# A change to a kernel

A Trainium2 kernel in Tile for eight cores. Each change is traced through the code before it is run; then its result is given, and at the end why.

## The inputs

From the reference program:

~~~python
D_MODEL = 1024
BATCH = 1
SEQ = 1024
DEPTH = 1
N_MEM = 256
EPS = 1e-6
NEG_INF = -1e30
D_FF = 2816
N_HEADS_A = 8
D_QK = 64
D_V = 64
Q_LORA = 256
KV_LORA = 256
N_IDX = 4
D_IDX = 64
TOPK_MAX = 256
Q_BLOCK = 128
CONV_CH = 512
CONV_WIDTH = 31
N_HEADS_M = 4
D_HEAD_M = 128
N_BRANCH = 3
SPLITS = (Q_LORA, KV_LORA, D_IDX, N_IDX, 2 * CONV_CH, N_HEADS_M * D_HEAD_M, N_BRANCH * D_MODEL)
D_IN = sum(SPLITS)
kernel_name = "hybrid_dsa_conformer_memory_block"
_drawn_inputs = setup_float32
def setup_float32(seed: int = 0) -> dict:
    key = jax.random.key(0)
    ks = iter(jax.random.split(key, 40))
    def dense(shape, fan_in):
        return jax.random.normal(next(ks), (DEPTH,) + shape, jnp.float32) * (fan_in ** -0.5)
    def gain(n):
        return 1.0 + 0.02 * jax.random.normal(next(ks), (DEPTH, n), jnp.float32)
    def bias(n):
        return 0.02 * jax.random.normal(next(ks), (DEPTH, n), jnp.float32)
    x = jax.random.normal(next(ks), (BATCH, SEQ, D_MODEL), jnp.float32)
    mem = jax.random.normal(next(ks), (BATCH, N_MEM, D_MODEL), jnp.float32)
    return {
        "x": x, "mem": mem,
        "ffn1_pre_g": gain(D_MODEL), "ffn1_post_g": gain(D_MODEL),
        "ffn1_w_gu": dense((D_MODEL, 2 * D_FF), D_MODEL), "ffn1_w_down": dense((D_FF, D_MODEL), D_FF),
        "mix_pre_g": gain(D_MODEL), "mix_post_g": gain(D_MODEL),
        "w_in": dense((D_MODEL, D_IN), D_MODEL),
        "q_norm_g": gain(Q_LORA), "kv_norm_g": gain(KV_LORA),
        "w_uq": dense((Q_LORA, N_HEADS_A * D_QK), Q_LORA),
        "w_uk": dense((KV_LORA, N_HEADS_A, D_QK), KV_LORA),
        "w_uv": dense((KV_LORA, N_HEADS_A, D_V), KV_LORA),
        "w_idx_q": dense((Q_LORA, N_IDX * D_IDX), Q_LORA),
        "idx_ln_g": gain(D_IDX), "idx_ln_b": bias(D_IDX),
        "w_dsa_o": dense((N_HEADS_A * D_V, D_MODEL), N_HEADS_A * D_V),
        "w_dw": dense((CONV_WIDTH, CONV_CH), CONV_WIDTH), "b_dw": bias(CONV_CH),
        "conv_ln_g": gain(CONV_CH), "conv_ln_b": bias(CONV_CH),
        "w_conv_out": dense((CONV_CH, D_MODEL), CONV_CH),
        "mem_norm_g": gain(D_MODEL),
        "w_mem_kv": dense((D_MODEL, 2 * N_HEADS_M * D_HEAD_M), D_MODEL),
        "w_mem_o": dense((N_HEADS_M * D_HEAD_M, D_MODEL), N_HEADS_M * D_HEAD_M),
        "w_out": dense((D_MODEL, D_MODEL), D_MODEL),
        "ffn2_pre_g": gain(D_MODEL), "ffn2_post_g": gain(D_MODEL),
        "ffn2_w_gu": dense((D_MODEL, 2 * D_FF), D_MODEL), "ffn2_w_down": dense((D_FF, D_MODEL), D_FF),
    }
def setup_float32(seed=0):
    import zlib
    import numpy as np
    out = dict(_drawn_inputs(seed))
    spreads = {}
    factors = {'ffn1_pre_g': 2.982,
     'ffn1_post_g': 4.151,
     'mix_post_g': 11.235,
     'q_norm_g': 4.911,
     'kv_norm_g': 8.0,
     'idx_ln_g': 5.5,
     'idx_ln_b': 5.389,
     'conv_ln_g': 29.592,
     'conv_ln_b': 34.56,
     'mem_norm_g': 8.0,
     'ffn2_pre_g': 23.153,
     'ffn2_post_g': 33.824,
     'b_dw': 5.812}
    for name, (base, spread) in spreads.items():
        noise = np.random.default_rng([zlib.crc32(name.encode()), seed]).standard_normal(out[name].shape)
        drawn = base * np.exp(spread * noise) if base else spread * noise
        out[name] = __import__('jax').numpy.asarray(drawn.astype(out[name].dtype))
    for name, factor in factors.items():
        out[name] = (out[name] * factor).astype(out[name].dtype)
    return out
def setup_inputs():
    return {k: jnp.asarray(v).astype(jnp.bfloat16) for k, v in setup_float32(0).items()}
~~~

## The kernel

This version passes the check below.

~~~python
from contextlib import ExitStack
import concourse.bass as bass
import concourse.tile as tile
from concourse import mybir
from concourse.masks import make_identity
from concourse.libnrt import PhysicalAddress, get_dma_mask_from_physical, logical_to_physical_core_id
from concourse.kernels.custom_comms.operand import DstId, remote_transfer
F32 = mybir.dt.float32
BF = mybir.dt.bfloat16
FH = mybir.dt.float16
I16 = mybir.dt.int16
U16 = mybir.dt.uint16
ACT = mybir.ActivationFunctionType
ALU = mybir.AluOpType
AX = mybir.AxisListType
GROUPS = [list(range(8))]
W_SLOTS = 9
EPS = 1e-6
BIG = float(2.0 ** 100)
TOPK = 256
def routes(arm, ranks, per):
    base = arm.logical - arm.logical % 8
    phys = {r: logical_to_physical_core_id(base + r, arm.node_id_4, trn_type="TRN2") for r in ranks}
    mask = {r: get_dma_mask_from_physical(arm.pa.phys, phys[r]) for r in ranks}
    taken, found = 0, []
    for r in sorted(ranks, key=lambda r: bin(mask[r]).count("1")):
        free = [e for e in range(16) if (mask[r] & ~taken) >> e & 1][:per]
        assert len(free) == per
        m = sum(1 << e for e in free)
        taken |= m
        found.append((r, phys[r], m))
    return found
def input_shard_spec():
    return {"w_mem_kv": (None, None, ("core_a", "core_b", "hbm"))}
def kernel(tc, ins, outs):
    nc = tc.nc
    out = outs[0]
    pid = nc.partition_id()
    with ExitStack() as ctx:
        P = lambda name, bufs=1, **kw: ctx.enter_context(tc.tile_pool(name=name, bufs=bufs, **kw))
        const = P("const")
        wpool = P("w", bufs=W_SLOTS)
        work = P("work")
        ps2 = P("ps2", bufs=1, space=bass.MemoryType.PSUM)
        convp = P("convp")
        ctx.enter_context(tc.manual_schedule())
        body(tc, nc, ins, out, pid, const, wpool, work, ps2, convp)
def body(tc, nc, ins, out, pid, const, wpool, work, ps2, convp):
    mm = nc.tensor.matmul
    def psA():
        return ps2.tile([128, 512], F32, name="psA", tag="A", bufs=2)
    def psB():
        return ps2.tile([128, 1024], F32, name="psB", tag="B", bufs=2)
    def psC(dt=F32, n=512):
        return ps2.tile([128, n], dt, name="psC", tag="C", bufs=2)
    def wk(shape, dt, name, tag=None, bufs=1):
        return work.tile(shape, dt, name=name, tag=tag or name, bufs=bufs)
    def sends_to(cc, arm, targets, per, sem, src, dst):
        out_ = []
        for r, phys, engines in routes(arm, targets, per):
            pa = PhysicalAddress.from_phys(phys)
            out_.append(remote_transfer(dst_ids=[DstId(rid=pa.rid, pnc=pa.pnc)], dma_engine_mask=engines,
                                        remote_sem=sem.sem, src=src, dst=dst))
        return out_
    def send(i, arr, src):
        for arm in tc.SwitchCoreId([mybir.EngineType.Pool]):
            T["cc"].remote_dma_fused(sends_to(T["cc"], arm, range(8), 2, T["cc"].sems[i], src, arr[:, arm.logical % 8, :]))
    def send_shift(i, arr, src):
        n = src.shape[-1]
        for arm in tc.SwitchCoreId([mybir.EngineType.Pool]):
            me, todo = arm.logical % 8, []
            for r, phys, engines in routes(arm, range(8), 2):
                pa = PhysicalAddress.from_phys(phys)
                off = 1 if r < me else 0
                todo.append(remote_transfer(dst_ids=[DstId(rid=pa.rid, pnc=pa.pnc)], dma_engine_mask=engines,
                                            remote_sem=T["cc"].sems[i].sem, src=src, dst=arr[:, (r - me) % 8, off:off + n]))
            T["cc"].remote_dma_fused(todo)
    def send_bc(i, arr, src):
        T["cc"].remote_dma_broadcast_einops(arr, src, remote_sem=T["cc"].sems[i], repeat="R p f -> S p R f")
    def arrive(i, arr):
        T["cc"].wait_inc(T["cc"].sems[i], 16, acquire=[arr])
    xb = wk([128, 1024], BF, "xb", "t1")
    nc.sync.dma_start(out=xb[:], in_=ins["x"][0].rearrange("(p r) d -> r p d", r=8)[bass.ds(pid, 1)].squeeze(0))
    def row_load(name, eng):
        t = wk([128, 1024], BF, "r_" + name, "grow", 4)
        eng.dma_start(out=t[:], in_=ins[name][0].partition_broadcast(128))
        return t
    g_f1 = row_load("ffn1_pre_g", nc.scalar)
    mhalf = const.tile([128, 1], F32, name="mhalf")
    nc.vector.memset(mhalf[:], -0.5)
    warm = const.tile([128, 1], F32, name="warm")
    nc.scalar.activation(warm[:], mhalf[:], ACT.Square)
    ident = const.tile([128, 128], BF, name="ident")
    make_identity(nc, ident[:])
    idh = const.tile([128, 128], FH, name="idh")
    nc.vector.tensor_copy(idh[:], ident[:])
    ones = const.tile([1, 128], BF, name="ones")
    nc.vector.memset(ones[:], 1.0)
    memb = wk([128, 2, 1024], BF, "memb", "z1")
    def keep_warm(n):
        z = psC()
        for i in range(n):
            mm(z[:], lhsT=ident[:], rhs=ident[:].unsqueeze(1).to_broadcast([128, 4, 128]), start=True, stop=True)
    keep_warm(14)
    def wtile():
        t = wpool.tile([128, 2048], BF, name="wt", tag="wt")
        return t[:]
    def w_cols(src, c0, n, t=None):
        t = wtile() if t is None else t
        v = t[:, :8 * n].rearrange("p (k n) -> p k n", k=8)
        nc.sync.dma_start(out=v, in_=src[:, c0:c0 + n].rearrange("(k p) n -> p k n", p=128))
        return v
    def w_rows(src, k0, t=None):
        t = wtile() if t is None else t
        v = t.rearrange("p (k n) -> p k n", k=2)
        nc.sync.dma_start(out=v, in_=src[k0 * 128:(k0 + 2) * 128, :].rearrange("(k p) n -> p k n", p=128))
        return v
    HALF = [slice(0, 512), slice(512, 1024)]
    def rpow(ss, add, more=None):
        m = wk([128, 1], F32, "rm", "rsm", 4)
        if more is None:
            nc.vector.tensor_scalar(m[:], ss, add, None, ALU.add)
        else:
            nc.vector.scalar_tensor_tensor(m[:], ss, add, more, ALU.add, ALU.add)
        r = wk([128, 1], F32, "rr", "rsr", 8)
        nc.gpsimd.tensor_tensor(r[:], m[:], mhalf[:], ALU.pow)
        return r
    def sumsq(src, n):
        junk = wk([128, 1024], BF, "sqj", "sqa")
        ss = wk([128, 1], F32, "ss", "ss", 8)
        nc.scalar.activation(junk[:, :n], src, ACT.Square, accum_out=ss[:])
        return ss
    def transpose8(src, dst, engs):
        for i, e in enumerate(engs):
            tp = psC(FH, 1024)
            tv = tp[:, 0:512].rearrange("p (k n) -> p k n", k=4)
            for k in range(4):
                nc.tensor.transpose(tv[:, k, :], src[:, (4 * i + k) * 128:(4 * i + k + 1) * 128], idh[:])
            if e == "v":
                nc.vector.tensor_copy(dst[:, 4 * i:4 * i + 4, :], tv)
            else:
                nc.scalar.copy(dst[:, 4 * i:4 * i + 4, :], tv)
    def pre_norm(x, g, name, two):
        ss = [wk([128, 1], F32, "ss", "ss", 8) for n in range(2)]
        junk = wk([128, 1024], BF, "sqj", "sqa")
        xg = wk([128, 1024], F32, "xg", "big")
        for n in range(2):
            nc.scalar.activation(junk[:, HALF[n]], x[:, HALF[n]], ACT.Square, accum_out=ss[n][:])
        for n in range(2):
            nc.vector.scalar_tensor_tensor(xg[:, HALF[n]], x[:, HALF[n]], 32.0, g[:, HALF[n]], ALU.mult, ALU.mult)
            if n == 0:
                r = rpow(ss[0][:], 1024.0 * EPS, ss[1][:])
        hi = wk([128, 1024], FH, "hi", "xn")
        nc.vector.tensor_scalar(hi[:, HALF[0]], xg[:, HALF[0]], r[:], None, ALU.mult)
        nc.scalar.activation(hi[:, HALF[1]], xg[:, HALF[1]], ACT.Copy, scale=r[:])
        hT = wk([128, 8, 128], FH, name, "hT")
        transpose8(hi, hT, "va")
        if not two:
            return [hT], None
        lo = wk([128, 1024], FH, "lo", "xl")
        lT = wk([128, 8, 128], FH, name + "l", "lT")
        for n in range(2):
            nc.vector.scalar_tensor_tensor(lo[:, HALF[n]], xg[:, HALF[n]], r[:], hi[:, HALF[n]], ALU.mult, ALU.subtract)
        return [hT, lT], lambda: transpose8(lo, lT, "va")
    def ffn(hts, low, w_gu, w_down, places={}, hooks={}):
        acc = [psA() for n in range(2)]
        pend = []
        def down(i, hh, wd):
            order = [(s, n) for n in range(2) for s in range(2)] if i == 10 else [(s, n) for s in range(2) for n in range(2)]
            for s, n in order:
                mm(acc[n][:], lhsT=hh[:, s, :], rhs=wd[:, s, HALF[n]], start=(i == 0 and s == 0), stop=(i == 10 and s == 1))
        for i in range(11):
            wg = w_cols(w_gu, i * 256, 256, places.get(3 * i))
            wu = w_cols(w_gu, 2816 + i * 256, 256, places.get(3 * i + 1))
            wd = w_rows(w_down, 2 * i, places.get(3 * i + 2))
            gu = ps2.tile([128, 4, 128], F32, name="gu", tag="B", bufs=2)
            nh = len(hts)
            order = [(s, a) for s in range(4) for a in range(nh)]
            for s, a in order:
                if i == 0 and nh == 2 and (s, a) == (0, 1):
                    low()
                w = (wg, wg, wu, wu)[s]
                nk = 6 if a else 8
                for k in range(nk):
                    mm(gu[:, s, :], lhsT=w[:, k, (s % 2) * 128:(s % 2 + 1) * 128], rhs=hts[a][:, k, :],
                       start=(k == 0 and a == 0), stop=(k == nk - 1 and a == nh - 1))
            th = wk([128, 2, 128], F32, "th", "th", 2)
            nc.scalar.activation(th[:], gu[:, 0:2, :], ACT.Tanh, scale=0.5)
            ga = wk([128, 2, 128], F32, "ga", "ga", 2)
            nc.vector.scalar_tensor_tensor(ga[:], th[:], 1.0, gu[:, 0:2, :], ALU.add, ALU.mult)
            hh = wk([128, 2, 128], FH, "hh", "hh", 3)
            nc.vector.tensor_tensor(hh[:], ga[:], gu[:, 2:4, :], ALU.mult)
            pend.append((i, hh, wd))
            if i >= 1:
                down(*pend.pop(0))
            for f in hooks.get(i, ()):
                f()
        down(*pend.pop(0))
        return acc
    def post_norm(acc, x, gp, ysc, osc, out_t):
        ss = [wk([128, 1], F32, "ss", "ss", 8) for n in range(2)]
        junk = wk([128, 1024], BF, "sqj", "sqa")
        t = wk([128, 1024], F32, "pt", "pt")
        for n in range(2):
            nc.scalar.activation(junk[:, HALF[n]], acc[n][:], ACT.Square, accum_out=ss[n][:])
        for n in range(2):
            nc.vector.scalar_tensor_tensor(t[:, HALF[n]], acc[n][:], 32.0 * osc, gp[:, HALF[n]], ALU.mult, ALU.mult)
            if n == 0:
                r = rpow(ss[0][:], 1024.0 * EPS * ysc * ysc, ss[1][:])
        for o, sl in out_t:
            nc.vector.scalar_tensor_tensor(o, t[:, sl], r[:], x[:, sl], ALU.mult, ALU.add)
    def halves(t):
        return [(t[:, HALF[n]], HALF[n]) for n in range(2)]
    hts, low = pre_norm(xb, g_f1, "hT1", True)
    T = {}
    gathers = ExitStack()
    def loads_r():
        T["rows"] = wk([1, 3, 1024], BF, "rows", "gt")
        for i, name in enumerate(("mem_norm_g", "ffn1_post_g", "mix_pre_g")):
            nc.sync.dma_start(out=T["rows"][:, i, :], in_=ins[name][:])
    def row_bcast(i, key):
        T[key] = wk([128, 1024], BF, key, "grow", 4)
        for n in range(2):
            z = psC()
            mm(z[:], lhsT=ones[:], rhs=T["rows"][:, i, HALF[n]], start=True, stop=True)
            nc.scalar.copy(T[key][:, HALF[n]], z[:])
    def loads_m():
        nc.sync.dma_start(out=memb[:], in_=ins["mem"][0].rearrange("(t p) d -> p t d", p=128))
    def loads_a():
        T["wmk"] = wk([128, 8, 128], BF, "wmk", "pm")
        nc.sync.dma_start(out=T["wmk"][:], in_=ins["w_mem_kv"][0].rearrange("(k p) n -> p k n", p=128))
        T["wdw"] = wk([32, 512], BF, "wdw_n")
        nc.sync.dma_start(out=T["wdw"][:31, :], in_=ins["w_dw"][0])
        T["b_dw"] = const.tile([1, 512], BF, name="b_dw")
        nc.sync.dma_start(out=T["b_dw"][:], in_=ins["b_dw"][:])
    def loads_b():
        T["sm_g"] = const.tile([128, 640], BF, name="sm_g")
        for name, c0, n in (("q_norm_g", 0, 256), ("kv_norm_g", 256, 256), ("idx_ln_g", 512, 64), ("idx_ln_b", 576, 64)):
            nc.sync.dma_start(out=T["sm_g"][:, c0:c0 + n], in_=ins[name][0].partition_broadcast(128))
    def loads_c():
        T["wiq"] = const.tile([128, 2, 4, 2, 64], BF, name="wiq")
        for hh in range(2):
            for k in range(2):
                nc.sync.dma_start(out=T["wiq"][:, k, :, hh, :], in_=ins["w_idx_q"][0][k * 128:(k + 1) * 128].rearrange("p (h d) -> p h d", h=4))
        T["wuq"] = const.tile([128, 2, 512], BF, name="wuq")
        nc.sync.dma_start(out=T["wuq"][:], in_=ins["w_uq"][0].rearrange("(k p) n -> p k n", p=128))
    def loads_d():
        T["wuk_n"] = wk([128, 2, 512], BF, "wuk_n", "pmT")
        nc.sync.dma_start(out=T["wuk_n"][:], in_=ins["w_uk"][0].rearrange("(k p) h d -> p k (h d)", p=128))
    def loads_e():
        for hh in range(2):
            for k in range(2):
                nc.sync.dma_start(
                    out=T["wuv"][:, k].rearrange("p (t two) n -> p t two n", two=2)[:, :, hh, hh * 64:(hh + 1) * 64],
                    in_=ins["w_uv"][0].rearrange("(k p) (t two) d -> p k t two d", p=128, two=2)[:, k, :, hh])
    def mem_norm(t):
        if t == 0:
            T["memT"] = wk([128, 8, 256], FH, "memT", "z2")
        ss = sumsq(memb[:, t, :], 1024)
        r = rpow(ss[:], 1024.0 * EPS)
        m1 = wk([128, 1024], F32, "m1", "rl")
        nc.vector.scalar_tensor_tensor(m1[:], memb[:, t, :], 32.0, T["g_mem"][:], ALU.mult, ALU.mult)
        mn = wk([128, 1024], FH, "mn", ("mn", "sqj")[t])
        nc.vector.tensor_scalar(mn[:], m1[:], r[:], None, ALU.mult)
        T["mn%d" % t] = mn
    def mem_t(t):
        transpose8(T["mn%d" % t], T["memT"][:, :, t * 128:(t + 1) * 128], "aa")
    def mem_kv():
        mkp = psC()
        for k in range(8):
            mm(mkp[:, :256], lhsT=T["wmk"][:, k, :], rhs=T["memT"][:, k, :], start=(k == 0), stop=(k == 7))
        T["mk_mine"] = wk([128, 256], FH, "mk_mine")
        nc.scalar.copy(T["mk_mine"][:], mkp[:, :256])
        mk_all, k_all = wk([128, 8, 256], FH, "mk_all"), wk([128, 8, 128], FH, "k_all")
        kv_all, u_all = wk([128, 8, 256], FH, "kv_all"), wk([128, 8, 532], FH, "u_all", "u")
        T["mk_all"], T["k_all"], T["kv_all"], T["u_all"] = mk_all, k_all, kv_all, u_all
        T["cc"] = gathers.enter_context(tc.collective(replica_groups=GROUPS, shared_outs=[mk_all[:], k_all[:], kv_all[:], u_all[:]],
                                                      sems=4, stream="in"))
        send_bc(0, mk_all[:], T["mk_mine"][:])
        arrive(0, mk_all[:])
    def mem_v():
        T["vmp"] = ps2.tile([128, 2, 4, 128], FH, name="vmp", tag="B", bufs=2)
        for m in range(2):
            for h in range(4):
                nc.tensor.transpose(T["vmp"][:, m, h, :], T["mk_all"][:, 4 + h, m * 128:(m + 1) * 128], idh[:])
    def conv_taps():
        wshp = psC()
        for ct in range(4):
            mm(wshp[:, ct * 31:(ct + 1) * 31], lhsT=T["wdw"][:31, ct * 128:(ct + 1) * 128], rhs=ident[:31, :31], start=True, stop=True)
        T["wsh"] = const.tile([128, 4, 31], F32, name="wsh")
        nc.vector.tensor_scalar(T["wsh"][:], wshp[:, :124].rearrange("p (c m) -> p c m", c=4), 0.5, None, ALU.mult)
    def conv_diag(i0, i1):
        if i0 == 0:
            T["diag"] = convp.tile([128, 4, 31, 128], BF, name="diag", tag="diag")
        for i in range(i0, i1):
            ct, m = divmod(i, 31)
            if i % 4 == 3:
                nc.scalar.activation(T["diag"][:, ct, m, :], ident[:], ACT.Copy, scale=T["wsh"][:, ct, m:m + 1])
            else:
                nc.vector.tensor_scalar(T["diag"][:, ct, m, :], ident[:], T["wsh"][:, ct, m:m + 1], None, ALU.mult)
    def uk_transposed():
        ukp = psC(BF, 1024)[:].rearrange("p (t c) -> p t c", t=4)
        for t in range(4):
            for k in range(2):
                nc.tensor.transpose(ukp[:, t, k * 128:(k + 1) * 128], T["wuk_n"][:, k, t * 128:(t + 1) * 128], ident[:])
        wukT = const.tile([128, 4, 256], BF, name="wukT")
        nc.scalar.copy(wukT[:], ukp)
        return wukT
    def masks_pool():
        T["big"] = wk([128, 1032], F32, "big", "big")
        nc.gpsimd.iota(T["big"][:], pattern=[[1, 1032]], base=0, channel_multiplier=-8, allow_small_or_imprecise_dtypes=True)
        T["bcnt"] = const.tile([128, 16, 3], F32, name="bcnt")
        nc.gpsimd.memset(T["bcnt"][:], 1e9)
        T["bval"] = const.tile([128, 16, 3], F32, name="bval")
        nc.gpsimd.memset(T["bval"][:], 0.0)
        for b in range(16):
            nc.gpsimd.memset(T["bval"][:, b, 0:1], float(2 ** b))
            nc.gpsimd.memset(T["bval"][:, b, 2:3], -float(2 ** (b - 1)) if b else -1.0)
        T["u_mine"] = wk([128, 4, 132], FH, "u_mine")
        nc.gpsimd.memset(T["u_mine"][:], 0.0)
        T["qh"] = wk([128, 8, 128], FH, "qh")
        nc.gpsimd.memset(T["qh"][:], 0.0)
        T["wuv"] = const.tile([128, 2, 8, 128], BF, name="wuv")
        nc.gpsimd.memset(T["wuv"][:], 0.0)
    def masks():
        big = T["big"]
        nc01 = wk([128, 1024], BF, "nc01", "mn")
        nc.vector.tensor_scalar(nc01[:], big[:, bass.ds(7 - pid, 1024)], 7.0, None, ALU.is_gt)
        T["kcap"] = wk([128, 1024], I16, "kcap")
        nc.vector.tensor_scalar(T["kcap"][:], nc01[:], -65535.0, 32767.0, ALU.mult, ALU.add)
    hooks = {
        0: [masks_pool, loads_r],
        2: [loads_m, masks, lambda: row_bcast(0, "g_mem")],
        3: [lambda: row_bcast(1, "gp1")],
        4: [loads_a, lambda: mem_norm(0)],
        5: [lambda: mem_norm(1), conv_taps],
        6: [lambda: mem_t(0), loads_b],
        7: [lambda: mem_t(1)],
        8: [mem_kv],
        9: [loads_d],
    }
    for i in range(5, 10):
        hooks.setdefault(i, []).append(lambda a=(i - 5) * 25: conv_diag(a, min(a + 25, 124)))
    acc = ffn(hts, low, ins["ffn1_w_gu"][0], ins["ffn1_w_down"][0], hooks=hooks)
    w_in = ins["w_in"][0]
    w2 = w_cols(w_in, 512, 68)
    w0 = w_cols(w_in, 0, 256)
    wq = [w_cols(w_in, 1604, 256)]
    w1 = w_cols(w_in, 256, 256)
    wq.append(w_cols(w_in, 1860, 256))
    loads_c()
    wu = [w_cols(w_in, 580 + i * 256, 256) for i in range(2)]
    wu += [w_cols(w_in, 1092 + i * 256, 256) for i in range(2)]
    x1 = wk([128, 1024], F32, "x1")
    mem_v()
    post_norm(acc, xb, T["gp1"], 2.0, 0.5, halves(x1))
    row_bcast(2, "g_mix")
    wukT = uk_transposed()
    keep_warm(14)
    u_mine = T["u_mine"]
    sm_g, wiq, wuq, wuv = T["sm_g"], T["wiq"], T["wuq"], T["wuv"]
    bcnt, bval, kcap, qh, diag = T["bcnt"], T["bval"], T["kcap"], T["qh"], T["diag"]
    mk_all, k_all, kv_all, u_all = T["mk_all"], T["k_all"], T["kv_all"], T["u_all"]
    hts, low = pre_norm(x1, T["g_mix"], "hT2", True)
    hT, lT = hts
    zk = psB()
    zb = [psA() for n in range(2)]
    z_k, z_ckv, z_cq = zk[:, 0:64], zb[0][:, 0:256], zb[1][:, 0:256]
    def proj(dst, h, w, start, stop):
        for k in range(8):
            mm(dst, lhsT=h[:, k, :], rhs=w[:, k, :], start=(start and k == 0), stop=(stop and k == 7))
    def proj_t(dst, w, c):
        for k in range(8):
            mm(dst, lhsT=w[:, k, c * 128:(c + 1) * 128], rhs=hT[:, k, :], start=(k == 0), stop=(k == 7))
    vm = wk([128, 2, 4, 128], FH, "vm")
    nc.scalar.copy(vm[:], T["vmp"][:])
    proj(zk[:, :68], hT, w2, True, False)
    proj(z_cq, hT, w0, True, False)
    low()
    zm = psC()
    zmv = zm[:].rearrange("p (i n) -> p i n", i=4)
    proj_t(zmv[:, 0, :], wq[0], 0)
    proj(zk[:, :68], lT, w2, False, True)
    proj(z_cq, lT, w0, False, True)
    def gate_weights(i):
        return [w_cols(w_in, 2116 + i * 512 + c * 256, 256) for c in range(2)]
    mark = wk([1, 3, 16], FH, "mark")
    marks = []
    def hold(src):
        nc.sync.dma_start(out=mark[:, len(marks), :], in_=src[0:1, 0:16])
        marks.append(src)
    st6 = wk([128, 6], F32, "st6")
    mv = wk([128, 2], F32, "mv")
    nc.vector.bn_stats(st6[:], z_k)
    nc.vector.bn_aggr(mv[:], st6[:])
    kr = rpow(mv[:, 1:2], EPS)
    widx = wk([128, 4], F32, "widx")
    nc.vector.tensor_copy(widx[:], zk[:, 64:68])
    kn = wk([128, 64], F32, "kn")
    nc.vector.scalar_tensor_tensor(kn[:], z_k, mv[:, 0:1], sm_g[:, 512:576], ALU.subtract, ALU.mult)
    kk = wk([128, 2, 64], FH, "kk")
    for half in range(2):
        nc.vector.scalar_tensor_tensor(kk[:, half, :], kn[:], kr[:], sm_g[:, 576:640], ALU.mult, ALU.add)
    ss_q = sumsq(z_cq, 256)
    rq = rpow(ss_q[:], 256.0 * EPS)
    cq1 = wk([128, 256], F32, "cq1", "cq1", 2)
    nc.vector.scalar_tensor_tensor(cq1[:], z_cq, 16.0, sm_g[:, 0:256], ALU.mult, ALU.mult)
    cqn = wk([128, 2, 256], FH, "cqn")
    nc.vector.tensor_scalar(cqn[:, 0, :], cq1[:], rq[:], None, ALU.mult)
    nc.vector.scalar_tensor_tensor(cqn[:, 1, :], cq1[:], rq[:], cqn[:, 0, :], ALU.mult, ALU.subtract)
    proj_t(zmv[:, 1, :], wq[0], 1)
    G = {4: [w_cols(w_in, 2116 + 4 * 512, 256)]}
    tp = psC(FH, 1024)
    nc.tensor.transpose(tp[:, 0:128], kk[:].rearrange("p a b -> p (a b)"), idh[:])
    kT = wk([128, 128], FH, "kT")
    nc.scalar.copy(kT[:], tp[:, 0:128])
    send(1, k_all[:], kT[:])
    hold(kT)
    G[4].append(w_cols(w_in, 2116 + 4 * 512 + 256, 256))
    G[5] = [w_cols(w_in, 2116 + 5 * 512, 256)]
    proj(z_ckv, hT, w1, True, True)
    ss_kv = sumsq(z_ckv, 256)
    rkv = rpow(ss_kv[:], 256.0 * EPS)
    tp = psC(FH, 1024)
    for i in range(4):
        nc.tensor.transpose(tp[:, i * 128:(i + 1) * 128], cqn[:, i // 2, (i % 2) * 128:(i % 2 + 1) * 128], idh[:])
    cqT = wk([128, 4, 128], FH, "cqT")
    nc.vector.tensor_copy(cqT[:], tp[:, 0:512].rearrange("p (i n) -> p i n", i=4))
    ckv1 = wk([128, 256], F32, "ckv1", "cq1", 2)
    nc.vector.scalar_tensor_tensor(ckv1[:], z_ckv, 16.0, sm_g[:, 256:512], ALU.mult, ALU.mult)
    ckvn = wk([128, 256], FH, "ckvn")
    nc.vector.tensor_scalar(ckvn[:], ckv1[:], rkv[:], None, ALU.mult)
    zi = psC()
    ziv = zi[:].rearrange("p (h n) -> p h n", h=4)
    for h in range(4):
        for i in range(4):
            mm(ziv[:, h, :], lhsT=wiq[:, i % 2, h].rearrange("p a b -> p (a b)"), rhs=cqT[:, i, :], start=(i == 0), stop=(i == 3))
    tp = ps2.tile([128, 1024], FH, name="tp", tag="B", bufs=2)
    for i in range(2):
        nc.tensor.transpose(tp[:, i * 128:(i + 1) * 128], ckvn[:, i * 128:(i + 1) * 128], idh[:])
    for i in range(2, 4):
        proj_t(zmv[:, i, :], wq[1], i - 2)
    qix = wk([128, 4, 128], FH, "qix")
    nc.scalar.copy(qix[:], ziv)
    nc.vector.tensor_tensor(qix[64:128], ziv[64:128], qix[64:128], ALU.subtract)
    snd = wk([128, 256], FH, "snd")
    nc.scalar.copy(snd[:], tp[:, 0:256])
    send_bc(2, kv_all[:], snd[:])
    arrive(1, k_all[:])
    hold(snd)
    G[5].append(w_cols(w_in, 2116 + 5 * 512 + 256, 256))
    sacc = wk([128, 1024], F32, "sacc", "big")
    def score(h):
        zs = psB()
        for n in range(2):
            mm(zs[:, HALF[n]], lhsT=qix[:, h, :], rhs=k_all[:, n * 4:(n + 1) * 4, :], start=True, stop=True)
        if h == 0:
            nc.vector.tensor_scalar(sacc[:], zs[:], 0.0, widx[:, 0:1], ALU.max, ALU.mult)
        else:
            rl = wk([128, 1024], F32, "rl", ("z2", "rl")[h % 2])
            nc.scalar.activation(rl[:], zs[:], ACT.Relu)
            nc.vector.scalar_tensor_tensor(sacc[:], rl[:], widx[:, h:h + 1], sacc[:], ALU.mult, ALU.add)
    score(0)
    score(1)
    zq = psC()
    zqv = zq[:].rearrange("p (i n) -> p i n", i=4)
    for i in range(4):
        for k in range(2):
            mm(zqv[:, i, :], lhsT=wuq[:, k, i * 128:(i + 1) * 128], rhs=cqT[:, k, :], start=(k == 0), stop=(k == 1))
    zu = [psA() for n in range(2)]
    zuv = [z[:].rearrange("p (i n) -> p i n", i=4) for z in zu]
    for i in range(2):
        proj_t(zuv[0][:, i, :], wu[0], i)
    score(2)
    qmT = wk([128, 4, 128], FH, "qmT")
    nc.scalar.copy(qmT[:], zmv)
    for i in range(2, 4):
        proj_t(zuv[0][:, i, :], wu[1], i - 2)
    score(3)
    qhv = qh[:].rearrange("p (i two) n -> p i two n", two=2)
    nc.scalar.copy(qhv[0:64, :, 0, :], zqv[0:64])
    nc.scalar.copy(qhv[64:128, :, 1, :], zqv[64:128])
    for i in range(4, 8):
        proj_t(zuv[1][:, i - 4, :], wu[i // 2], i % 2)
    thu = wk([128, 4, 128], F32, "thu", "bt")
    nc.scalar.activation(thu[:], zuv[1], ACT.Tanh, scale=0.5)
    ua = wk([128, 4, 128], F32, "ua", "by")
    nc.scalar.copy(ua[:], zuv[0])
    nc.gpsimd.tensor_tensor(thu[:], thu[:], ua[:], ALU.mult)
    nc.gpsimd.tensor_tensor(u_mine[:, :, 4:132], thu[:], ua[:], ALU.add)
    send_shift(3, u_all[:], u_mine[:].rearrange("p a b -> p (a b)"))
    for i in range(2, 4):
        G[i] = gate_weights(i)
    hold(u_mine[:, 0, 4:20])
    ml = psB()
    for h in range(4):
        mm(ml[:, h * 256:(h + 1) * 256], lhsT=qmT[:, h, :], rhs=mk_all[:, h, :], start=True, stop=True)
    mls = wk([128, 4, 256], F32, "mls", "pt")
    nc.scalar.copy(mls[:], ml[:].rearrange("p (h m) -> p h m", h=4))
    amx = wk([128, 1], F32, "amx")
    nc.vector.tensor_reduce(amx[:], sacc[:], AX.X, ALU.max, apply_absolute_value=True)
    nc.vector.tensor_scalar(amx[:], amx[:], 1e-30, 1.0 / 32760.0, ALU.max, ALU.mult)
    ksc = wk([128, 1], F32, "ksc")
    nc.vector.reciprocal(ksc[:], amx[:])
    key = wk([128, 1024], I16, "key", "t1")
    nc.vector.scalar_tensor_tensor(key[:].rearrange("p (q r) -> p r q", r=8), sacc[:].rearrange("p (r q) -> p r q", r=8), ksc[:],
                                   kcap[:].rearrange("p (q r) -> p r q", r=8), ALU.mult, ALU.min)
    cand = wk([128, 1], F32, "cand")
    junk3 = wk([128, 16, 3], F32, "junk3")
    nmx8 = wk([128, 4, 2], F32, "nmx8")
    nmx = wk([128, 4], F32, "nmx")
    smr = wk([128, 4], F32, "smr")
    pm = wk([128, 4, 256], FH, "pm", "pm")
    sm = wk([128, 4], F32, "sm")
    msc = 128.0 ** -0.5
    def mem_max(h, i):
        nc.vector.tensor_reduce(nmx8[:, h, i:i + 1], mls[:, h, i * 128:(i + 1) * 128], AX.X, ALU.max, negate=True)
    fill = {15 - i: lambda h=i // 2, i=i % 2: mem_max(h, i) for i in range(8)}
    fill[7] = lambda: nc.vector.tensor_reduce(nmx[:], nmx8[:], AX.X, ALU.min)
    fill[6] = lambda: nc.vector.tensor_scalar(nmx[:], nmx[:], msc, None, ALU.mult)
    fill[2] = lambda: nc.vector.reciprocal(smr[:], sm[:])
    def mem_exp():
        for h in range(4):
            nc.scalar.activation(pm[:, h, :], mls[:, h, :], ACT.Exp, bias=nmx[:, h:h + 1], scale=msc, accum_out=sm[:, h:h + 1])
    def mem_scale():
        for h in range(2):
            nc.scalar.activation(pm[:, h, :], pm[:, h, :], ACT.Copy, scale=smr[:, h:h + 1])
            nc.gpsimd.tensor_scalar(pm[:, 2 + h, :], pm[:, 2 + h, :], smr[:, 2 + h:3 + h], None, ALU.mult)
    def bisect(hi, lo):
        for b in range(hi, lo - 1, -1):
            jk = wk([128, 1024], BF, "jk", "sqj")
            nc.vector.tensor_scalar(jk[:], key[:], bval[:, b, 1:2], 0.0, ALU.is_ge, ALU.add, accum_out=bcnt[:, b, 0:1])
            if b in fill:
                fill[b]()
            nc.vector.scalar_tensor_tensor(junk3[:, b, :], bcnt[:, b, :], float(TOPK), bval[:, b, :], ALU.is_ge, ALU.mult,
                                           accum_out=bval[:, b - 1, 1:2] if b else cand[:])
    gt = wk([128, 3, 8, 128], FH, "gt")
    mg = wk([128, 8, 128], F32, "mg", "pt")
    def gate(i):
        wgt = G[i] if i in G else gate_weights(i)
        zg = psC()
        zgv = zg[:].rearrange("p (i n) -> p i n", i=4)
        for j in range(4):
            proj_t(zgv[:, j, :], wgt[j // 2], j % 2)
        nc.scalar.activation(gt[:, i // 2, (i % 2) * 4:(i % 2 + 1) * 4, :], zgv, ACT.Tanh, scale=0.5)
    def branch_out(bi, oT, ws, half, first):
        y = psC()
        yv = y[:].rearrange("p (i n) -> p i n", i=4)
        for j in range(4):
            c = half * 4 + j
            for k in range(4):
                mm(yv[:, j, :], lhsT=ws[k // 2][:, k % 2, c * 128:(c + 1) * 128], rhs=oT[:, k, :], start=(k == 0), stop=(k == 3))
        sl = slice(half * 4, half * 4 + 4)
        if first:
            nc.vector.scalar_tensor_tensor(mg[:, sl], gt[:, bi, sl], 1.0, yv, ALU.add, ALU.mult)
        else:
            t = wk([128, 4, 128], F32, "bt2", ("bt", "by")[half])
            nc.vector.scalar_tensor_tensor(t[:], gt[:, bi, sl], 1.0, yv, ALU.add, ALU.mult)
            nc.gpsimd.tensor_tensor(mg[:, sl], mg[:, sl], t[:], ALU.add)
    bisect(15, 3)
    arrive(2, kv_all[:])
    kvT = wk([128, 2, 1024], FH, "kvT", "z1")
    for i in range(2):
        nc.gpsimd.tensor_copy(kvT[:, i, :].rearrange("p (k r q) -> p k r q", k=8, r=8),
                              kv_all[:, :, i * 128:(i + 1) * 128].rearrange("p r (k q) -> p k r q", q=16))
    arrive(3, u_all[:])
    gathers.close()
    gate(4)
    qlT = wk([128, 2, 8, 16, 8], FH, "qlT")
    for half in range(2):
        zl = psB()
        for h in range(8):
            mm(zl[:, h * 128:(h + 1) * 128], lhsT=wukT[:, h // 2, half * 128:(half + 1) * 128], rhs=qh[:, h, :], start=True, stop=True)
        zlv = zl[:].rearrange("p (h j q) -> p h j q", h=8, j=8)
        for hh in range(2):
            o = qlT[:, half, :, :, hh * 4:(hh + 1) * 4].rearrange("p j q h -> p h j q")
            nc.scalar.activation(o, zlv[:, hh * 4:(hh + 1) * 4], ACT.Copy, scale=0.125)
    gate(5)
    gate(2)
    gate(3)
    ckv = wk([128, 8, 256], FH, "ckv", "z2")
    for g in range(2):
        tp = psC(FH, 1024)
        tv = tp[:].rearrange("p (k c) -> p k c", k=4)
        for k in range(4):
            for i in range(2):
                nc.tensor.transpose(tv[:, k, i * 128:(i + 1) * 128], kvT[:, i, (g * 4 + k) * 128:(g * 4 + k + 1) * 128], idh[:])
        nc.scalar.copy(ckv[:, g * 4:(g + 1) * 4, :], tv)
        gate(g)
        if g == 0:
            mem_exp()
            bisect(2, 0)
            mem_scale()
    wmo = [w_rows(ins["w_mem_o"][0], 2 * i) for i in range(2)]
    pmT = wk([128, 4, 2, 128], FH, "pmT", "pmT")
    omT = wk([128, 4, 128], FH, "omT")
    def mem_pt():
        tp = psC(FH, 1024)
        tv = tp[:].rearrange("p (h m n) -> p h m n", h=4, m=2)
        for h in range(4):
            for m in range(2):
                nc.tensor.transpose(tv[:, h, m, :], pm[:, h, m * 128:(m + 1) * 128], idh[:])
        nc.scalar.copy(pmT[:], tv)
    def mem_out():
        zo = psC()
        zov = zo[:].rearrange("p (h n) -> p h n", h=4)
        for h in range(4):
            for m in range(2):
                mm(zov[:, h, :], lhsT=vm[:, m, h, :], rhs=pmT[:, h, m, :], start=(m == 0), stop=(m == 1))
        nc.scalar.copy(omT[:], zov)
    zc = psA()
    zcv = zc[:].rearrange("p (c n) -> p c n", c=4)
    def conv(ct):
        for d in range(31):
            a, b = divmod(d, 8)
            c0 = ct * 132 + 4 - a
            mm(zcv[:, ct, :], lhsT=diag[:, ct, 30 - d, :], rhs=u_all[:, b, c0:c0 + 128], start=(d == 0), stop=False)
        mm(zcv[:, ct, :], lhsT=T["b_dw"][:, ct * 128:(ct + 1) * 128], rhs=ones[:], start=False, stop=True)
    loads_e()
    g_cln = wk([128, 2, 512], BF, "g_cln", "grow", 4)
    nc.sync.dma_start(out=g_cln[:, 0, :], in_=ins["conv_ln_g"][0].partition_broadcast(128))
    nc.sync.dma_start(out=g_cln[:, 1, :], in_=ins["conv_ln_b"][0].partition_broadcast(128))
    wco = [w_rows(ins["w_conv_out"][0], 2 * i) for i in range(2)]
    wdo = [w_rows(ins["w_dsa_o"][0], 2 * i) for i in range(2)]
    sht = wk([128, 16], F32, "sht")
    nc.vector.scalar_tensor_tensor(sht[:], bcnt[:, :, 0], float(TOPK), bcnt[:, :, 0], ALU.is_lt, ALU.mult)
    eq = wk([128, 1024], BF, "eq", "xn")
    nc.vector.tensor_scalar(eq[:], key[:], cand[:], None, ALU.is_equal)
    need = wk([128, 1], F32, "need")
    nc.vector.tensor_reduce(need[:], sht[:], AX.X, ALU.max)
    cand1 = wk([128, 1], F32, "cand1")
    nc.vector.tensor_scalar(cand1[:], cand[:], 1.0, None, ALU.add)
    nc.vector.tensor_scalar(need[:], need[:], -1.0, float(TOPK), ALU.mult, ALU.add)
    pre = wk([128, 1024], F32, "pre", "big")
    tmp = wk([128, 1024], I16, "tmp", "xl")
    n01 = wk([128, 1024], BF, "n01")
    def cut(c):
        sl = HALF[c]
        nc.vector.tensor_tensor_scan(pre[:, sl], eq[:, sl], eq[:, sl], pre[:, 511:512] if c else 0.0, ALU.add, ALU.max)
    def cut2(c):
        sl = HALF[c]
        nc.vector.scalar_tensor_tensor(tmp[:, sl], pre[:, sl], need[:], key[:, sl], ALU.is_le, ALU.add)
        nc.vector.tensor_scalar(n01[:, sl].rearrange("p (k r q) -> p k r q", k=4, r=8), tmp[:, sl].rearrange("p (k q r) -> p k r q", k=4, q=16),
                                cand1[:], -BIG, ALU.is_lt, ALU.mult)
    ORDER = [3, 2, 7, 6, 5, 4, 1, 0]
    lm = {}
    def spread(js):
        for j in js:
            nk = 128 * (j + 1)
            lm[j] = wk([128, nk], BF, "lm%d" % j, {7: "k_all", 6: "kcap", 3: "cqn", 2: "cqT", 1: "ckvn", 0: "kn"}.get(j))
            nc.sync.dma_start(out=lm[j][:], in_=n01[16 * j:16 * j + 16, :nk].unsqueeze(1).to_broadcast([16, 8, nk]))
    pj_ = wk([128, 2, 1024], FH, "pj", "mk_all")
    pT_ = wk([128, 2, 1024], FH, "pT", "kv_all")
    oLT = wk([128, 2, 8, 8, 16], FH, "oLT", "rl")
    S = {}
    def logits(i):
        j = ORDER[i]
        nk = 128 * (j + 1)
        lg = psB()
        for c in range(0, nk, 512):
            c1 = min(c + 512, nk)
            for half in range(2):
                mm(lg[:, c:c1], lhsT=qlT[:, half, j].rearrange("p q h -> p (q h)"), rhs=kvT[:, half, c:c1], start=(half == 0), stop=(half == 1))
        S[i] = lg
    def soft(i):
        nk = 128 * (ORDER[i] + 1)
        ngm = wk([128, 1], F32, "ngm", "ngm", 3)
        nc.vector.tensor_tensor_reduce(out=S[i][:, :nk], in0=S[i][:, :nk], in1=lm[ORDER[i]][:], scale=-1.0, scalar=3e38,
                                       op0=ALU.add, op1=ALU.min, accum_out=ngm[:])
        pj = pj_[:, i % 2, :]
        sj = wk([128, 1], F32, "sj", "sj", 3)
        nc.scalar.activation(pj[:, :nk], S[i][:, :nk], ACT.Exp, bias=ngm[:], scale=-1.0, accum_out=sj[:])
        S[i] = (pj, sj)
    def scale(i):
        nk = 128 * (ORDER[i] + 1)
        pj, sj = S[i]
        rj = wk([128, 1], F32, "rj", "rj", 3)
        nc.vector.reciprocal(rj[:], sj[:])
        nc.vector.tensor_scalar(pj[:, :nk], pj[:, :nk], rj[:], None, ALU.mult)
    def trans(i):
        j = ORDER[i]
        nk = 128 * (j + 1)
        pj = S[i][0]
        tp = psC(FH, 1024)
        for k in range(j + 1):
            nc.tensor.transpose(tp[:, k * 128:(k + 1) * 128], pj[:, k * 128:(k + 1) * 128], idh[:])
        pT = pT_[:, i % 2, :]
        if i % 2 == 0:
            nc.vector.tensor_copy(pT[:, :nk], tp[:, :nk])
        else:
            nc.scalar.copy(pT[:, :nk], tp[:, :nk])
        S[i] = pT
    def olat(i):
        j = ORDER[i]
        ol = psA()
        for half in range(2):
            for k in range(j + 1):
                mm(ol[:, half * 128:(half + 1) * 128], lhsT=ckv[:, k, half * 128:(half + 1) * 128], rhs=S[i][:, k * 128:(k + 1) * 128],
                   start=(k == 0), stop=(k == j))
        src = ol[:, 0:256].rearrange("p (a q h) -> p a h q", a=2, h=8)
        dst = oLT[:, :, :, j, :]
        nc.scalar.copy(dst, src)
    oT = wk([128, 4, 128], FH, "oT")
    mgb = wk([128, 8, 128], FH, "mgb")
    def heads_out(g):
        tok = slice(g * 64, (g + 1) * 64)
        zo = psC()
        zov = zo[:, 0:256].rearrange("p (t n) -> p t n", t=4)
        for t in range(4):
            for i, (hh, half) in enumerate(((0, 0), (0, 1), (1, 0), (1, 1))):
                h = 2 * t + hh
                mm(zov[:, t, :], lhsT=wuv[:, half, h, :], rhs=oLT[:, half, h, g * 4:(g + 1) * 4, :].rearrange("p j q -> p (j q)"), start=(i == 0), stop=(i == 3))
        nc.scalar.copy(oT[:, :, tok], zov)
    def merge(g):
        tok = slice(g * 64, (g + 1) * 64)
        for half in range(2):
            sl = slice(half * 4, half * 4 + 4)
            y = psC()
            yv = y[:, 0:256].rearrange("p (c n) -> p c n", c=4)
            for i in range(4):
                c = half * 4 + i
                for k in range(4):
                    mm(yv[:, i, :], lhsT=wdo[k // 2][:, k % 2, c * 128:(c + 1) * 128], rhs=oT[:, k, tok], start=(k == 0), stop=(k == 3))
            t = wk([128, 4, 64], F32, "bt3", ("pmT", "vm")[half])
            nc.vector.scalar_tensor_tensor(t[:], gt[:, 0, sl, tok], 1.0, yv, ALU.add, ALU.mult)
            nc.vector.tensor_tensor(mgb[:, sl, tok], mg[:, sl, tok], t[:], ALU.add)
    ycT = wk([128, 4, 128], FH, "ycT")
    cT = wk([128, 4, 128], FH, "cT")
    C = {}
    def conv_rows():
        nc.scalar.copy(ycT[:], zcv)
    def conv_stats():
        C["rows"] = rows = psC(FH, 1024)
        for ct in range(4):
            nc.tensor.transpose(rows[:, ct * 128:(ct + 1) * 128], ycT[:, ct, :], idh[:])
        st6 = wk([128, 6], F32, "cst6")
        C["mv"] = mv = wk([128, 2], F32, "cmv")
        nc.vector.bn_stats(st6[:], rows[:, 0:512])
        nc.vector.bn_aggr(mv[:], st6[:])
        C["r"] = rpow(mv[:, 1:2], EPS)
        C["yc"] = wk([128, 512], F32, "yc", "sqj")
        nc.vector.scalar_tensor_tensor(C["yc"][:], rows[:, 0:512], mv[:, 0:1], g_cln[:, 0, :], ALU.subtract, ALU.mult)
        C["yn"] = wk([128, 512], FH, "ycn")
        nc.vector.scalar_tensor_tensor(C["yn"][:], C["yc"][:], C["r"][:], g_cln[:, 1, :], ALU.mult, ALU.add)
    def conv_silu():
        tp = psC(FH, 1024)
        for ct in range(4):
            nc.tensor.transpose(tp[:, ct * 128:(ct + 1) * 128], C["yn"][:, ct * 128:(ct + 1) * 128], idh[:])
        ta = wk([128, 512], F32, "ta", "lT")
        nc.scalar.activation(ta[:], tp[:, 0:512], ACT.Tanh, scale=0.5)
        C["ta"], C["hv"] = ta, wk([128, 512], F32, "hv", "pm")
        nc.scalar.activation(C["hv"][:], tp[:, 0:512], ACT.Copy, scale=0.5)
    def conv_gate():
        nc.vector.scalar_tensor_tensor(cT[:].rearrange("p a b -> p (a b)"), C["ta"][:], 1.0, C["hv"][:], ALU.add, ALU.mult)
    FILL = {
        0: [lambda: conv(3), conv_rows],
        1: [lambda: branch_out(2, omT, wmo, 0, True)],
        2: [lambda: branch_out(2, omT, wmo, 1, True), conv_stats],
        3: [conv_silu],
        4: [conv_gate],
        5: [lambda: branch_out(1, cT, wco, 0, False)],
        6: [lambda: branch_out(1, cT, wco, 1, False), lambda: heads_out(1)],
    }
    cut(0)
    nc.vector.scalar_tensor_tensor(need[:], cand[:], -32767.5, need[:], ALU.is_gt, ALU.mult)
    cut2(0)
    cut(1)
    cut2(1)
    spread((3, 2))
    spread((7, 6, 5, 4, 1, 0))
    wo = [w_rows(ins["w_out"][0], 2 * i) for i in range(4)]
    gpm = row_load("mix_post_g", nc.sync)
    g_f2 = row_load("ffn2_pre_g", nc.sync)
    gp2 = row_load("ffn2_post_g", nc.sync)
    conv(0)
    mem_pt()
    conv(1)
    mem_out()
    logits(0)
    logits(1)
    conv(2)
    soft(0)
    soft(1)
    scale(0)
    for i in range(8):
        trans(i)
        if i + 2 < 8:
            logits(i + 2)
        if i + 1 < 8:
            scale(i + 1)
        if i + 2 < 8:
            soft(i + 2)
        if i:
            olat(i - 1)
        for f in FILL.get(i, ()):
            f()
    olat(7)
    merge(1)
    heads_out(0)
    keep_warm(2)
    merge(0)
    acc = [psA() for n in range(2)]
    for k, n in [(k, n) for kh in range(2) for n in range(2) for k in range(kh * 4, kh * 4 + 4)]:
            mm(acc[n][:], lhsT=mgb[:, k, :], rhs=wo[k // 2][:, k % 2, HALF[n]], start=(k == 0), stop=(k == 7))
    x2 = x1
    wx = convp.tile([128, 9, 2048], BF, name="wx", tag="diag")
    keep_warm(18)
    post_norm(acc, x1, gpm, 2.0, 1.0, halves(x2))
    hts, low = pre_norm(x2, g_f2, "hT3", False)
    parts = [slice(n * 256, (n + 1) * 256) for n in range(4)]
    every = [wx[:, 5 + n, :].rearrange("p (b c) -> p b c", c=256) for n in range(4)]
    def clear():
        for e in every:
            nc.gpsimd.memset(e, 0.0)
    places = {i: wx[:, i, :] for i in range(9)}
    places.update({18 + i: wx[:, i, :] for i in range(5)})
    acc = ffn(hts, low, ins["ffn2_w_gu"][0], ins["ffn2_w_down"][0], places, hooks={4: [clear]})
    ob = [wk([128, s.stop - s.start], BF, "ob%d" % n, ("t1", "sqj", "xl", "xn")[n]) for n, s in enumerate(parts)]
    rows = out[0].rearrange("(p r) d -> p r d", r=8)
    with tc.collective(replica_groups=GROUPS, shared_outs=every, sems=5, stream="out") as cc:
        passed = cc.remote_sem_update_broadcast(cc.sems[4]).ins
        cc.wait_inc(cc.sems[4], passed.remote_sem_inc(), acquire=every)
        post_norm(acc, x2, gp2, 2.0, 0.5, [(o[:], s) for o, s in zip(ob, parts)])
        for arm in tc.SwitchCoreId([mybir.EngineType.Pool]):
            me = arm.logical % 8
            for n in range(4):
                if me:
                    cc.remote_dma_fused(sends_to(cc, arm, [0], 8, cc.sems[n], ob[n][:], every[n][:, me, :]))
                else:
                    cc.wait_inc(cc.sems[n], 56, acquire=[every[n]])
    for n in range(4):
        nc.scalar.dma_start(out=rows[:, 0, parts[n]], in_=ob[n][:])
        nc.sync.dma_start(out=rows[:, 1:8, parts[n]], in_=every[n][:, 1:8, :])
~~~

## The check

Each version is built for the chip and then run in the instruction-level simulator with its race detector on. The run must end, and the outputs must be finite and agree with the reference within bounds. A version can fail by a data race, a semaphore race, a deadlock, NaN or inf, wrong values, a read of memory that it has not written, or a refusal by the build. The simulator fills memory that was never written with NaN and refuses most reads of bytes that still belong to an earlier tile. Tile gives a tile its slot at its first write; tiles of one tag take their slots in the order in which the code first writes them, while other ready work may be reordered; a deadlock over slots is found when the kernel is built.

## Change 1, to the kernel above

~~~diff
--- before.py
+++ after.py
@@ -671,16 +671,10 @@
         sj = wk([128, 1], F32, "sj", "sj", 3)
         nc.scalar.activation(pj[:, :nk], S[i][:, :nk], ACT.Exp, bias=ngm[:], scale=-1.0, accum_out=sj[:])
         S[i] = (pj, sj)
-    def scale(i):
-        nk = 128 * (ORDER[i] + 1)
-        pj, sj = S[i]
-        rj = wk([128, 1], F32, "rj", "rj", 3)
-        nc.vector.reciprocal(rj[:], sj[:])
-        nc.vector.tensor_scalar(pj[:, :nk], pj[:, :nk], rj[:], None, ALU.mult)
     def trans(i):
         j = ORDER[i]
         nk = 128 * (j + 1)
-        pj = S[i][0]
+        pj, sj = S[i]
         tp = psC(FH, 1024)
         for k in range(j + 1):
             nc.tensor.transpose(tp[:, k * 128:(k + 1) * 128], pj[:, k * 128:(k + 1) * 128], idh[:])
@@ -689,17 +683,24 @@
             nc.vector.tensor_copy(pT[:, :nk], tp[:, :nk])
         else:
             nc.scalar.copy(pT[:, :nk], tp[:, :nk])
-        S[i] = pT
+        S[i] = (pT, sj)
     def olat(i):
         j = ORDER[i]
+        pT, sj = S[i]
         ol = psA()
+        for k in range(j + 1):
+            mm(ol[:, 0:256], lhsT=pT[:, k * 128:(k + 1) * 128], rhs=ckv[:, k, :], start=(k == 0), stop=(k == j))
+        rj = wk([128, 1], F32, "rj", "rj", 3)
+        nc.vector.reciprocal(rj[:], sj[:])
+        on = wk([128, 256], FH, "on", "on", 2)
+        nc.scalar.activation(on[:], ol[:, 0:256], ACT.Copy, scale=rj[:])
+        S[i] = (on, ol)
+    def olat_t(i):
+        on, ol = S[i]
+        tp = ol[:, 256:384].bitcast(FH)
         for half in range(2):
-            for k in range(j + 1):
-                mm(ol[:, half * 128:(half + 1) * 128], lhsT=ckv[:, k, half * 128:(half + 1) * 128], rhs=S[i][:, k * 128:(k + 1) * 128],
-                   start=(k == 0), stop=(k == j))
-        src = ol[:, 0:256].rearrange("p (a q h) -> p a h q", a=2, h=8)
-        dst = oLT[:, :, :, j, :]
-        nc.scalar.copy(dst, src)
+            nc.tensor.transpose(tp[:, half * 128:(half + 1) * 128], on[:, half * 128:(half + 1) * 128], idh[:])
+        nc.scalar.copy(oLT[:, :, :, ORDER[i], :], tp.rearrange("p (a q h) -> p a h q", a=2, h=8))
     oT = wk([128, 4, 128], FH, "oT")
     mgb = wk([128, 8, 128], FH, "mgb")
     def heads_out(g):
@@ -759,7 +760,8 @@
         3: [conv_silu],
         4: [conv_gate],
         5: [lambda: branch_out(1, cT, wco, 0, False)],
-        6: [lambda: branch_out(1, cT, wco, 1, False), lambda: heads_out(1)],
+        6: [lambda: branch_out(1, cT, wco, 1, False)],
+        7: [lambda: heads_out(1)],
     }
     cut(0)
     nc.vector.scalar_tensor_tensor(need[:], cand[:], -32767.5, need[:], ALU.is_gt, ALU.mult)
@@ -781,21 +783,22 @@
     conv(2)
     soft(0)
     soft(1)
-    scale(0)
     for i in range(8):
         trans(i)
         if i + 2 < 8:
             logits(i + 2)
-        if i + 1 < 8:
-            scale(i + 1)
         if i + 2 < 8:
             soft(i + 2)
+        if i > 1:
+            olat_t(i - 2)
         if i:
             olat(i - 1)
         for f in FILL.get(i, ()):
             f()
+    olat_t(6)
     olat(7)
     merge(1)
+    olat_t(7)
     heads_out(0)
     keep_warm(2)
     merge(0)
~~~

### Trace

**Step 1, hunks in order.**
- `scale(i)` is removed: its reciprocal of `sj` and its in-place scaling of `pj_`. `trans` now unpacks `pj, sj`.
- `trans` stores `(pT, sj)`. `olat` swaps operands: `ol[:, 0:256]` is [row, latent], summed over k. `rj` (3 buffers) moves here. A new `on`, [128,256] fp16, tag "on" with 2 buffers, is written by ScalarE.
- `olat_t` is new: two transposes into `ol[:, 256:384].bitcast(FH)`, then a ScalarE copy into `oLT`.
- `FILL`: `heads_out(1)` moves from entry 6 to entry 7.
- Loop: `scale` calls go; `olat_t(i - 2)` precedes `olat(i - 1)`; after the loop come `olat_t(6)`, `olat(7)`, `merge(1)`, `olat_t(7)`, `heads_out(0)`.

**Step 2, mathematics of the new `olat`.** `lhsT=pT[:, k*128:...]` is [128 keys, 128 rows] and `rhs=ckv[:, k, :]` is [128 keys, 256]. The output is therefore [128 rows, 256 latents], with N=256 inside one bank. Rows are (q h), from `qlT ... "p q h -> p (q h)"`. Both `sj` and `rj` are per row, hence per partition, which is what `scale=rj[:]` needs. Exp with `bias=ngm` peaks at 1, so fp16 holds the unscaled weights and each sum is at least about 1. Dividing after the product equals dividing before it, up to rounding.

**Step 3, layout of `olat_t`.** Transposing `on[:, half*128:...]` gives [latent, (q h)], so `tp` is [128, (a q h)] with a=2, q=16, h=8. The rearrangement `"p (a q h) -> p a h q"` is the one used before, and the destination `oLT[:, :, :, j, :]` is [2, 8, 16] per partition. They agree.

**Step 4, legality of the PSUM view.** `ol` occupies 2048 bytes. Columns 256:384 are bytes 1024 to 1535, which hold 256 fp16 values. Each transpose writes 128 contiguous fp16 at a 4-byte boundary with input and output dtype equal. By the Trainium skill's PSUM page, a 2-byte transpose writes pairs as words; even counts and unit steps land correctly here. It also clears the bank's written-bits. Does that spoil an open sum? The only group in that bank, `ol[:, 0:256]`, ended with `stop=(k == j)` and was read into `on` before the transposes, which take `on` as input. Nothing accumulates there afterwards. The copy reads all 256 elements, each just written.

**Step 5, PSUM slots of tag A (two).** `zc` holds one slot until `conv_rows` in `FILL[0]`. Trip 1: `olat(0)` takes the other. Trip 2: `olat_t(0)`, then `olat(1)` in `zc`'s freed slot. Trip 3: `olat_t(1)`, then `olat(2)`, needing `ol` 0, whose last reader is the copy in trip 2. Trip 7: `olat_t(5)`, then `olat(6)`. Afterwards `olat_t(6)`, and `olat(7)` reuses `ol` 5's slot. The final `acc` pair follows `olat_t(7)`. Every release precedes its claim, and two live tiles never share a bank.

**Step 6, `sj`, three buffers.** The removed `scale(i+1)` read `sj` before `soft(i+2)`. Now the reader is in `olat(i-1)`, written after `soft(i+2)` in the same trip. Trip 0: `soft(2)` fills the third slot. Trip 1: `soft(3)` writes a fourth `sj`, while `sj` 0 awaits `reciprocal(rj[:], sj[:])` in `olat(0)`, later in the text. Is this a slot deadlock?

The ScalarE Exp(3) waits for the VectorE reciprocal(0). On VectorE the preceding work is the `tensor_tensor_reduce` of `soft(3)`, which needs `logits(3)`, `lm[6]` and an `ngm` slot freed by Exp(0). None needs Exp(3). reciprocal(0) itself needs only Exp(0)'s sum and a free `rj`. So it can run while ScalarE waits, and there is no cycle among the queues. In the middle, trip 4: Exp(6) waits for reciprocal(3); `rj` 3 reuses `rj` 0's slot, released by ScalarE's `on` 0 in trip 1. Last, trip 5: Exp(7) waits for reciprocal(4), with `rj` 1 released in trip 2. Again no cycle.

This still requires work later in the text to pass a blocked first write. The printed code already depends on that: `wmo`, `wco`, `wdo` and `wo` make 2+2+2+4 = 10 live "wt" tiles against `W_SLOTS = 9`. The tenth load precedes in the text the `branch_out(2, ...)` calls that release `wmo`. A strictly textual allocator would stop there. That blocked writer is on the sync queue rather than ScalarE, so some doubt about the schedule remains.

**Step 7, `pj_`, `pT_`, `on`, psB.** `soft(i+2)` overwrites `pj_[i%2]` after `trans(i)`'s transposes. `trans(i)` overwrites `pT_[i%2]`, last read by `olat(i-2)` in trip i-1. `on` i reuses `on` i-2, whose transposes are in trip i, ahead of `olat(i-1)`; for `olat(2)` in trip 3, `on` 0 was read in trip 2. `logits(i+2)` needs Exp(i), issued earlier. Tile orders these across engines by its tracked dependencies.

**Step 8, readers of `oLT`.** `heads_out(1)` reads j=4..7, which `ORDER` places at i=2..5. `olat_t(5)` runs in trip 7 before `FILL[7]`, so all four are written. `heads_out(0)` reads j=0..3, i = 7, 6, 1, 0, and follows `olat_t(7)`. `merge(1)` needs `oT[:, :, 64:128]` from trip 7 and both `branch_out(1, ...)` halves, from trips 5 and 6. No unwritten element is read.

**Step 9, space.** Summing tags padded to 32 bytes: const 14272, wpool 36864, convp max(31744, 36864) = 36864, work about 122432; total 210432. Tag "on" adds 2×512 = 1024, giving 211456. The usable figure is about 208 KiB, leaving about 1.3 KiB. Hidden scratch in helpers is not shown, so the margin is narrow but positive.

**Step 10, forecast.** No value, coverage or bank fault appears. The riskiest new access is Exp's write of the fourth `sj`. It is closed by `nc.vector.reciprocal(rj[:], sj[:])` in `olat`, which depends on nothing the blocked Exp produces. A build-time deadlock there is the main residual risk, followed by space. The version is expected to pass.

Verdict before the run: it passes the check (chance of passing: 75 in 100).

### Result

The version passed the check.

## Why change 1 passed

A near version read memory that it had not written, or went out of bounds:

~~~text
concourse.bass_interp.WorkerFailure: Worker process crashed during simulation: 2 (exit code 1), 3 (exit code 1), 4 (exit code 1), 7 (exit code 1), 8 (exit code 1)
Worker 2 raised RuntimeError: Attempt to read data for sbuf tensor oLT_3100 (id: 250) accessed memory that's potentially conflicting with
- rl_2148 (line 57, id: 189)
(The other workers' errors are in this exception's `raised`, and on stderr.)
~~~

From that version to this one:

~~~diff
--- before.py
+++ after.py
@@ -761,5 +761,6 @@
         4: [conv_gate],
         5: [lambda: branch_out(1, cT, wco, 0, False)],
-        6: [lambda: branch_out(1, cT, wco, 1, False), lambda: heads_out(1)],
+        6: [lambda: branch_out(1, cT, wco, 1, False)],
+        7: [lambda: heads_out(1)],
     }
     cut(0)
~~~

The place most easily broken is `heads_out(1)`, which reads `oLT[:, half, h, 4:8, :]`, the columns for j = 4 to 7. With `ORDER = [3, 2, 7, 6, 5, 4, 1, 0]` these come from i = 2, 3, 4 and 5. The change postpones each `oLT` write: `olat(i)` now stops at `on`, and the copy sits in `olat_t(i)`, issued one trip after `olat(i)`. Hence `olat_t(5)` runs in trip 7, and `7: [lambda: heads_out(1)]` follows it there.

The near version left `heads_out(1)` in entry 6. Trip 6 runs `olat_t(4)` and `olat(5)` before the `FILL` calls, so column j = 4 was not yet written. `oLT` has tag "rl", used earlier by a `rl` tile of `score`, and the message says just this: a read of `oLT_3100` conflicts with `rl_2148`. It names the tensors but not the column; j = 4 is the only unwritten one of the four.

In the kernel before the change, `olat(5)` wrote `oLT` itself in trip 6, ahead of `FILL[6]`, so entry 6 was right there.

The deciding rule, that bytes still belonging to an earlier tile may not be read, comes from the check and the message. Tile orders a read after the writes traced before it; it cannot order it after one traced later.

The trace in hindsight. Step 8 decided it: it counted `olat_t(5)` in trip 7 before `FILL[7]`, which is the order the near version breaks. The space total of 211456 bytes recounts, leaving about 1,300. The result settles the two doubts left open: the fourth `sj`, whose Exp precedes `reciprocal(rj[:], sj[:])` in the text, brought no deadlock, and the build found room. Step 6 rested partly on how the builder lets later work pass a blocked first write, which is not printed, and step 9 on unshown helper scratch. Step 10 named `sj` as the riskiest access; the near version's failure lay at `oLT`. No run shows the chip.

To carry over. When a pipelined loop's stage is split so that a buffer's write moves one trip later, map each consumer's indices through the loop's order table and check that it runs after the last write it needs, the more so where the buffer shares a tag with an older tile.
